# A change to a kernel

A Trainium2 kernel in raw Bass. Each change is traced through the code before it is run; then its result is given, and at the end why.

## The inputs

From the reference program:

~~~python
D_MODEL = 1024
BATCH = 1
SEQ = 256
DEPTH = 1
D_CONV = D_MODEL // 2
D_POOL = D_MODEL // 2
D_SC = D_MODEL // 2
CONV_A_K = 31
SC_K = 3
POOL_WINDOWS = (2, 4, 8, 16)
N_POOL_GROUPS = len(POOL_WINDOWS)
POOL_GROUP_DIM = D_POOL // N_POOL_GROUPS
POOL_OUT_DIM = D_MODEL // N_POOL_GROUPS
MAX_WINDOW = max(POOL_WINDOWS)
N_BRANCH = 3
PROJ_SPLITS = (D_CONV, 2 * D_CONV, 2 * D_CONV + D_POOL, 2 * D_CONV + D_POOL + D_SC,
               2 * D_CONV + D_POOL + 2 * D_SC, 2 * D_CONV + D_POOL + 3 * D_SC)
D_IN_PROJ = 2 * D_CONV + D_POOL + 3 * D_SC + N_BRANCH * D_MODEL
N_MEM = 256
XATTN_HEADS = 4
XATTN_HEAD_DIM = D_MODEL // XATTN_HEADS
MOE_GROUPS = 4
EXPERTS_PER_GROUP = 4
N_EXPERTS = MOE_GROUPS * EXPERTS_PER_GROUP
EXPERT_TOP_K = 2
D_EXPERT = D_MODEL // 4
EPS = 1e-6
DEPTH_2 = 2
N_MIXERS = 2
N_NSA_LAYERS = (DEPTH_2 + 1) // 2
N_DIFF_LAYERS = DEPTH_2 // 2
HEAD_DIM = 64
ROPE_DIM = HEAD_DIM // 4
ROPE_THETA = 500000.0
NSA_HEADS = D_MODEL // HEAD_DIM
def setup_inputs(seed=0):
    out = dict(first_inputs(seed))
    for name, value in second_inputs(seed + 1).items():
        if name != "x":
            out[name + "_2"] = value
    return out
def setup_inputs(seed=0):
    import zlib
    import numpy as np
    out = dict(_drawn_inputs(seed))
    spreads = {}
    factors = {'ln_a_g': 2.955,
     'ln_a_b': 2.871,
     'pool_scale': 4.573,
     'norm_x_g': 8.0,
     'norm_mem_g': 4.842,
     'b_rg': 8.0,
     'b_re': 8.0,
     'norm_f_g': 3.289,
     'ln_mix_g_2': 8.0,
     'ln_mlp_g_2': 2.886,
     'b_ada_2': 2.696,
     'nsa_b_gate_2': 8.0,
     'nsa_q_gain_2': 8.0,
     'nsa_k_gain_2': 8.0,
     'nsa_pe_k_2': 8.0,
     'nsa_pe_v_2': 3.385,
     'diff_q_gain_2': 8.0,
     'diff_k_gain_2': 8.0,
     'diff_lk1_2': 3.752,
     'diff_lq2_2': 8.0,
     'diff_lk2_2': 8.0,
     'diff_subln_g_2': 172.739}
    for name, (base, spread) in spreads.items():
        noise = np.random.default_rng([zlib.crc32(name.encode()), seed]).standard_normal(out[name].shape)
        drawn = base * np.exp(spread * noise) if base else spread * noise
        out[name] = __import__('jax').numpy.asarray(drawn.astype(out[name].dtype))
    for name, factor in factors.items():
        out[name] = (out[name] * factor).astype(out[name].dtype)
    return out
~~~

## The kernel

This version passes the check below. Parts that the changes do not touch are left out, as marked.

~~~python
from contextlib import ExitStack
import numpy as np
import concourse.bass as bass
from concourse import mybir
F32 = mybir.dt.float32
F32R = mybir.dt.float32r
BF16 = mybir.dt.bfloat16
I32 = mybir.dt.int32
ALU = mybir.AluOpType
ACT = mybir.ActivationFunctionType
AXX = mybir.AxisListType.X
P = 128
T = 256
D = 1024
KB = D // P
# ... lines 16 to 46 left out
def shape_constants():
    c = {}
    c["ident"] = np.eye(P, dtype=np.float32)
    c["ones"] = np.ones((P, P), np.float32)
# ... lines 51 to 91 left out
CONST = [("ident", P), ("ones", P), ("causal", P), ("rotate", P), ("halves", P), ("cmp_mask", 32),
# ... lines 93 to 98 left out
    src = {"mix_g": rows(a["norm_mix_g"][0]), "conv_b": rows(a["conv_a_b"][0]), "ln_g": rows(a["ln_a_g"][0]),
           "ln_b": rows(a["ln_a_b"][0]), "pool_s": rows(a["pool_scale"][0]), "x_g": rows(a["norm_x_g"][0]),
           "mem_g": rows(a["norm_mem_g"][0]), "ffn_g": rows(a["norm_ffn_g"][0]), "f_g": rows(a["norm_f_g"]),
           "mix2_g": a["ln_mix_g_2"].rearrange("l (b f) -> (l b) f", f=P),
           "mlp2_g": a["ln_mlp_g_2"].rearrange("l (b f) -> (l b) f", f=P),
           "conv_c": a["conv_c_w"][0].rearrange("k (b f) -> (k b) f", f=P), "cond": rows(a["c_2"][0]),
# ... lines 105 to 121 left out
class Turn:
# ... lines 123 to 125 left out
    def at(self, kind, n):
        return n if self.reg is None else self.reg * self.step[kind] + n
# ... lines 128 to 135 left out
def panel_plan(a):
# ... lines 137 to 154 left out
    add("w_o", [cols(a["w_o"][0], i * HID) for i in range(4)])
    add("x_q", [cols(a["w_xq"][0], i * HID) for i in range(4)])
    add("x_o", [cols(a["w_xo"][0], i * HID) for i in range(4)])
# ... lines 158 to 160 left out
    moe = [gate(0), up(0)]
    for e in range(EXPERTS - 1):
        moe += [gate(e + 1), up(e + 1), down(e)]
    add("moe", moe + [down(EXPERTS - 1)])
# ... lines 165 to 168 left out
    add("n_o", [cols(a["nsa_w_out_2"][0], i * HID) for i in range(4)])
# ... lines 170 to 180 left out
    add("d_o", [cols(a["diff_w_out_2"][0], i * HID) for i in range(4)])
    add("mlp1", mlp(1))
    return plan, first
def fill_plan():
    first, count, at = {}, {}, 0
    for name, n in (("x_t", 4), ("vecs", 1), ("mix_stat", 1), ("a_gate", 2), ("mem_t", 4), ("a_val", 2), ("mem_stat", 1),
                    ("c_x", 2), ("c_c", 2), ("c_b", 2), ("u_pool", 2), ("gates", 12), ("x_k", 4), ("ln_stat", 1), ("x_v", 2), ("lv_stat", 1),
                    ("x_v2", 2), ("c_out", 4), ("a_out", 4), ("pool_out", 4), ("w_o", 4), ("x_stat", 1),
                    ("x_q", 4), ("x_att", 2 * X_HEADS), ("x_o", 4), ("ffn_stat", 1), ("router", 1),
                    ("moe_head", 1), ("gate_rows", 8), ("moe_up0", 1), ("moe", 30), ("mod0", 1), ("f_stat", 1), ("n_stat", 1), ("n_q", 4),
                    ("n_kc", 1), ("n_vc", 1), ("n_ks", 1), ("n_vs", 1), ("n_kw", 1), ("n_vw", 1), ("n_gate", 1),
                    ("n_sums", 1), ("cmp_hid", 2), ("n_spread", 6), ("cmp_out", 1), ("n_rope", 4), ("cmp_stat", 1), ("n_rope2", 2),
                    ("cmp_score", 1), ("n_att_head", 4), ("cmp_turn", 2), ("n_att", 4 * HEADS - 4), ("n_o", 4), ("m0_stat", 1), ("mlp0", CHUNKS), ("mod1", 1),
                    ("d_stat", 1), ("d_q", 4), ("d_k", 4), ("d_sums", 1), ("d_v", 2), ("d_spread", 8),
                    ("d_v2", 1), ("d_rope", 4), ("d_v3", 1), ("d_rope2", 4), ("d_att", 3 * DIFF_HEADS), ("s_sums", 1), ("s_spread", 4), ("d_o", 4),
# ... lines 196 to 200 left out
def program(nc, a, out):
    plan, PN = panel_plan(a)
    FL, FL_N = fill_plan()
    ctx = ExitStack()
    with ctx:
# ... lines 206 to 208 left out
        NORMS = ("x", "ffn", "f", "n", "m0", "d", "m1")
        PER_NORM = {"squared": 4, "summed": 1, "scaled": 4, "hi": 4, "ready": 4}
        def shared(name):
# ... lines 212 to 214 left out
            before = [t for t in NORMS[:NORMS.index(tag)] if not (t == "f" and what in ("scaled", "hi", "ready"))]
            return "norm_" + what, PER_NORM[what] * len(before)
        def sig(name, n):
            return S(name), n + shared(name)[1]
        def S(name):
            name = shared(name)[0]
            if name not in sems:
                sems[name] = ctx.enter_context(nc.semaphore(name))
            return sems[name]
# ... lines 224 to 226 left out
        x_t = sb("x_t", [P, KB, T])
        h_hi = sb("h_hi", [P, KB, T], F32R)
        h_lo = sb("h_lo", [P, KB, T], F32R)
# ... lines 230 to 234 left out
        ident, ones = const["ident"], const["ones"]
# ... lines 236 to 241 left out
        norm = sb("norm", [P, 3, T])
# ... lines 243 to 245 left out
        router_w = sb("router_w", [P, KB, 20])
        router_b = sb("router_b", [P, 20])
        gate_w = sb("gate_w", [P, KB, 48])
        gate_b = sb("gate_b", [P, 48])
        lam_in = sb("lam_in", [P, 4, HD])
        mod = sb("mod", [P, 48])
        mod_g = sb("mod_g", [P, 16])
        gain2 = sb("gain2", [P, KB])
        cond = sb("cond", [P, KB])
# ... lines 255 to 257 left out
        def blk(i, n=1):
            return arena[:, i * T:(i + n) * T].rearrange("p (b t) -> p b t", b=n)
# ... lines 260 to 263 left out
        def bank(f):
            return ring[f % BANKS]
# ... lines 266 to 273 left out
        SQX, Q, X_P, X_PT = 40, 48, 0, 4
# ... lines 275 to 316 left out
        def moe_fill(e):
            return FL["moe_head"] if e == 0 else FL["moe"] + 2 * (e - 1)
        def up_fill(e):
            return FL["moe_up0"] if e == 0 else FL["moe"] + 2 * (e - 1) + 1
# ... lines 321 to 364 left out
        def drained_wait(eng, f):
            eng.wait_ge(S(f"drained{f % BANKS}"), f // BANKS + 1)
        block = ctx.enter_context(nc.Block())
        @block.sync
        def _(sp):
# ... lines 370 to 372 left out
            for name, per, source in (("gates", 4, gates_source), ("moe", 12, moe_source),
                                      ("mlp0", 8, mlp_source(0)), ("mlp1", 8, mlp_source(1))):
                head = {"gates": 0, "moe": 2, "mlp0": 1, "mlp1": 1}[name]
# ... lines 376 to 389 left out
        def _(pool):
# ... lines 391 to 401 left out
            for name, n in CONST:
                if name not in ("ident", "ones"):
# ... lines 404 to 461 left out
            pool.wait_ge(S("xo_ready"), 4)
            ada_loads(0)
            pool.wait_ge(S("no_ready"), 4)
# ... lines 465 to 467 left out
        def _(pe):
            turn = Turn()
            use = {"acc": 0}
            def mm(dst, lhs, rhs, start, stop, **kw):
                return nc.tensor.matmul(dst, lhs, rhs, start=start, stop=stop, **kw)
            def open_fill(f):
                if f >= BANKS:
                    pe.wait_ge(S(f"drained{f % BANKS}"), turn.at("bank", f // BANKS))
            def open_panel(p):
                pe.wait_ge(S("panel_split"), turn.at("panel", p + 1))
            def linear(p, f, nk, nb, hi, lo, ready=None, dst=None):
# ... lines 479 to 481 left out
                for b in range(nb):
                    if b % 2 == 0:
                        open_fill(f + b // 2)
                    o = bank(f + b // 2)[:, (b % 2) * T:(b % 2 + 1) * T]
                    for k in range(nk):
                        if ready and b == 0:
                            ready(k)
                        c = slice(b * P, (b + 1) * P)
                        mm(o, wh[:, k, c], hi(k), k == 0, False)
                        mm(o, wh[:, k, c], lo(k), False, False)
                        last = mm(o, wl[:, k, c], hi(k), False, k == nk - 1)
                last.then_inc(S("panel_done"), 1)
            def linear_rows(p, f, ready=None):
                open_panel(p)
                wh = w_hi[p % SPL][:].rearrange("p (k n) -> p k n", k=KB)
                wl = w_lo[p % SPL][:].rearrange("p (k n) -> p k n", k=KB)
                open_fill(f)
                for t in range(2):
                    o = bank(f)[:, t * T:(t + 1) * T]
                    for k in range(KB):
                        if ready and t == 0:
                            ready(k)
                        c = slice(t * P, (t + 1) * P)
                        mm(o, h_hi[:, k, c], wh[:, k, :], k == 0, False)
                        mm(o, h_hi[:, k, c], wl[:, k, :], False, False)
                        last = mm(o, h_lo[:, k, c], wh[:, k, :], False, k == KB - 1)
                last.then_inc(S("panel_done"), 1)
            def h_ready(sem):
                def ready(k):
# ... lines 511 to 520 stand in the diff
                for k in range(n):
                    if n < KB and k == 0:
                        pe.wait_ge(S(sem), 1)
                    elif n == KB and k % 2 == 0:
                        pe.wait_ge(*sig(sem, k // 2 + 1))
                    last = mm(bank(f)[:, 0:T], ones[:], src(k), k == 0, k == n - 1)
                last.then_inc(S(tag + "_summed"), 1)
            pe.wait_ge(S("ident_landed"), 16)
            def turn_rows(name, at0, sem):
                for i in range(4):
                    f = FL[name] + i
                    open_fill(f)
                    for b in range(2):
# ... lines 534 to 538 left out
            turn_rows("x_t", 0, "x_turned")
            pe.wait_ge(S("vecs_landed"), 16 * N_VEC_DMA)
            pe.wait_ge(S("gains_landed"), 16 * 2 * len(GAIN_ROWS))
            open_fill(FL["vecs"])
# ... lines 543 to 546 left out
            stats("mix", lambda k: blk(SQ + k)[:, 0], "mix_squared")
            full("a_gate", h_ready("mix_ready"))
            pe.wait_ge(S("mem_landed"), 16)
            turn_rows("mem_t", 2048, "mem_turned")
            full("a_val")
            stats("mem", lambda k: blk(SQ + k)[:, 0], "mem_squared")
            for name in ("c_x", "c_c", "c_b", "u_pool"):
                full(name)
            pe.wait_ge(S("consts_landed"), 16 * N_CONST_DMA)
            with pe.Fori(0, LOOP_TRIPS) as r:
                turn.reg, turn.step = r, {"panel": 4, "bank": 1}
                for j in range(4):
                    linear(PN["gates"] + j, FL["gates"] + j, KB, 2, lambda k: h_hi[:, k, :], lambda k: h_lo[:, k, :])
                turn.reg = None
            full("x_k", h_ready("mem_ready"))
            stats("ln", lambda k: blk(SIG, 4)[:, k], "conv_done", n=4)
            for i in range(4):
                linear_rows(PN["x_v"] + i, x_v_fill(i))
                if i == 1:
                    stats("lv", lambda k: blk(CX, 4)[:, k], "conv_squared", n=4)
# ... lines 567 to 569 left out
            pe.wait_ge(S("a_split"), 1)
            for i in range(2):
                linear(PN["a_out"] + i, FL["a_out"] + 2 * i, 4, 4, lambda k: h_hi[:, k, :], lambda k: h_lo[:, k, :])
            pe.wait_ge(S("p_split"), 1)
            p = PN["pool_out"]
            open_panel(p)
            for g in range(4):
                f = FL["pool_out"] + g
                open_fill(f)
                for b in range(2):
                    c = slice(g * 256 + b * P, g * 256 + (b + 1) * P)
                    o = bank(f)[:, b * T:(b + 1) * T]
                    mm(o, w_hi[p % SPL][:, c], h_hi[:, 4 + g, :], True, False)
# ... lines 583 to 590 stand in the diff
                open_fill(f)
                if h == 0:
                    for i in range(4):
                        drained_wait(pe, FL["x_q"] + i)
                for t in range(2):
                    for k in range(2):
                        last = mm(bank(f)[:, t * T:(t + 1) * T], blk(Q, 8)[:, 2 * h + k, t * P:(t + 1) * P],
                                  blk(KEYS, 8)[:, 2 * h + k, :], k == 0, k == 1)
                last.then_inc(S("x_scored"), 1)
            x_scores(0)
            x_scores(1)
            for h in range(X_HEADS):
                f = FL["x_att"] + t_fill(h, X_HEADS)
                open_fill(f)
# ... lines 605 to 608 left out
                                                   blk(X_P + 2 * (h % 2), 2)[:, t, m * P:(m + 1) * P], ident[:])
                last.then_inc(S("x_p_turned"), 1)
                if h + 2 < X_HEADS:
                    x_scores(h + 2)
                drained_wait(pe, f)
                vals = blk(VALS, 8).rearrange("p (t c) n -> p t (c n)", t=2)
                for d in range(2):
                    for m in range(2):
                        last = mm(acc[h][:, d * T:(d + 1) * T], vals[:, m, h * 256 + d * P:h * 256 + (d + 1) * P],
                                  blk(X_PT + 2 * (h % 2), 2)[:, m], m == 0, m == 1)
                last.then_inc(S("x_o_done"), 1)
            def pairs_ready(sem):
                def ready(k):
# ... lines 622 to 629 stand in the diff
            pe.wait_ge(S("small_landed"), 16 * N_SMALL_DMA)
            for t in range(2):
                for k in range(KB):
                    last = mm(bank(f)[:, t * 32:t * 32 + 20], blk(SQX, 8)[:, k, t * P:(t + 1) * P], router_w[:, k, :],
                              k == 0, k == KB - 1)
            last.then_inc(S("routed"), 1)
            ready = h_ready("ffn_ready")
            linear(PN["moe"], moe_fill(0), KB, 2, lambda k: h_hi[:, k, :], lambda k: h_lo[:, k, :], ready)
            pe.wait_ge(S("gates_made"), 1)
            for e in range(EXPERTS):
                f = FL["gate_rows"] + e // 2
                if e % 2 == 0:
                    open_fill(f)
                for t in range(2):
                    last = mm(bank(f)[:, (e % 2) * T + t * P:(e % 2) * T + (t + 1) * P],
# ... lines 645 to 647 left out
            linear(PN["moe"] + 1, up_fill(0), KB, 2, lambda k: h_hi[:, k, :], lambda k: h_lo[:, k, :])
            def open_sums():
                for k in range(4):
                    mm(acc[k][:], zero_b[:, 0:P], zero_b[:], True, False, skip_group_check=True)
            def down(p, slot, last_one=False):
# ... lines 653 to 655 left out
                for b in range(KB):
                    o = acc[b // 2][:, (b % 2) * T:(b % 2 + 1) * T]
                    c = slice(b * P, (b + 1) * P)
                    for k in range(2):
                        i = 2 * slot + k
                        mm(o, wh[:, k, c], e_hi[:, i, :], False, False, skip_group_check=True)
                        mm(o, wh[:, k, c], e_lo[:, i, :], False, False, skip_group_check=True)
                        last = mm(o, wl[:, k, c], e_hi[:, i, :], False, last_one and k == 1, skip_group_check=True)
                last.then_inc(S("panel_done"), 1)
            def expert_step(e):
                p = PN["moe"] + 2 + 3 * e
                for i in range(2):
                    linear(p + i, moe_fill(e + 1) + i, KB, 2, lambda k: h_hi[:, k, :], lambda k: h_lo[:, k, :])
# ... lines 669 to 679 left out
            down(PN["moe"] + 3 * EXPERTS - 1, (EXPERTS - 1) % 2, True)
            def modulation(l):
                f = FL[f"mod{l}"]
                open_fill(f)
                pe.wait_ge(S("ada_used"), 32 * (l + 1))
                for j in range(48):
                    last = mm(bank(f)[:, j:j + 1], flat(ADA, j * P, P), ones[:, 0:1], True, True)
                last.then_inc(S("mod_summed"), 1)
            modulation(0)
            stats("f", lambda k: blk(SQX, 8)[:, k], "f_squared")
            stats("n", lambda k: blk(SQ_N, 8)[:, k], "n_squared")
            full("n_q", h_ready("n_ready"))
            full("n_kc")
            full("n_vc")
            full("n_ks")
            linear_rows(PN["n_vs"], FL["n_vs"])
            full("n_kw")
            linear_rows(PN["n_vw"], FL["n_vw"])
            f = FL["n_gate"]
            open_fill(f)
            for t in range(2):
                for k in range(KB):
                    c = slice(t * P, (t + 1) * P)
                    mm(bank(f)[:, t * 48:(t + 1) * 48], h_hi[:, k, c].bitcast(F32), gate_w[:, k, :], k == 0, False)
                    last = mm(bank(f)[:, t * 48:(t + 1) * 48], h_lo[:, k, c].bitcast(F32), gate_w[:, k, :],
                              False, k == KB - 1)
            last.then_inc(S("n_gated"), 1)
            def row_sums(name, blocks, sq, sem, width=32, table="sum_rows"):
                f = FL[name]
                open_fill(f)
                for b in range(blocks):
                    sem(b)
                    last = mm(bank(f)[0:width, 0:T], const[table][:, b * width:(b + 1) * width], sq(b), b == 0,
# ... lines 713 to 720 left out
            for i, (z, w1, pe0) in enumerate(((Z_K, CK1, 96), (Z_V, CV1, 112))):
                f = FL["cmp_hid"] + i
                open_fill(f)
# ... lines 724 to 726 left out
                for j in range(16):
                    mm(bank(f)[:, 0:60], w[:, j, :], zv[:, :, 2 * j:2 * j + STRIDE * (NC - 1) + 1:STRIDE], j == 0, j == 15)
                for j in range(16):
                    last = mm(bank(f)[:, 60:61], w[:, j, :], vec[:, 2, pe0 + j:pe0 + j + 1], j == 0, j == 15)
                last.then_inc(S("cmp_hidden"), 1)
            def spread(name, pairs, sem, rows=32, table=None, width=P):
                tab = table
                pe.wait_ge(S(sem), 1)
                for j in range(pairs):
                    f = FL[name] + j
                    open_fill(f)
                    for i in range(2):
                        last = mm(bank(f)[:, i * T:(i + 1) * T], tab[0:rows, (2 * j + i) * P:(2 * j + i + 1) * P],
                                  norm[0:rows, 2, :], True, True)
                    last.then_inc(S("spread_" + name), 1)
            def rotate(name, j, src, sem):
                f = rope_fill(name, j)
                open_fill(f)
                pe.wait_ge(S(sem), j + 1)
                mm(bank(f)[:], const["rotate"][:], src, True, True).then_inc(S("rotated_" + name), 1)
# ... lines 747 to 749 left out
            open_fill(f)
            pe.wait_ge(S("cmp_silu"), 1)
            mm(bank(f)[:, 0:60], flat(CK2, 0, P), hid_k, True, True)
            for g in range(GROUPS):
                src = hid_v8[:, g].rearrange("p r n -> p (r n)")
                last = mm(bank(f)[:, 64 + g * HD:64 + (g + 1) * HD], src, flat(CK2, P, HD), True, True)
# ... lines 756 to 761 left out
            open_fill(f)
            pe.wait_ge(S("cmp_squared"), 1)
            mm(bank(f)[:, 0:60], const["halves"][:], k_sq, True, True).then_inc(S("summed_cmp"), 1)
# ... lines 765 to 769 left out
            open_fill(f)
            for t in range(2):
                w = HEADS * NC
                mm(bank(f)[:, t * w:(t + 1) * w], ident_b[:],
                   cmp_b[:, t * 16:t * 16 + NC].unsqueeze(1).to_broadcast([P, HEADS, NC]), True, False)
                for b in range(HEADS // 2):
                    last = mm(bank(f)[:, t * w + 2 * b * NC:t * w + 2 * (b + 1) * NC],
# ... lines 777 to 779 left out
            def pair_scores(f, q, keys):
                open_fill(f)
                for t, c0 in ((0, 0), (1, P)):
                    mm(bank(f)[:, c0:c0 + (t + 1) * P], q[:, t * P:(t + 1) * P], keys[:, 0:(t + 1) * P], True, False)
                    last = mm(bank(f)[:, c0 + t * P:c0 + (t + 1) * P], ident_b[:], causal_b[:], False, True)
# ... lines 785 to 790 left out
            def turn_pair(f, src):
                open_fill(f)
# ... lines 793 to 799 left out
            for t in range(2):
                f = FL["cmp_turn"] + t
                open_fill(f)
# ... lines 803 to 807 left out
                drained_wait(pe, FL["cmp_turn"] + t)
            for h in range(HEADS):
                pe.wait_ge(S("n_probs"), h + 1)
                turn_pair(n_t_fill(h), n_p(h, 0))
                turn_pair(n_t_fill(h) + 1, n_p(h, 1)).then_inc(S("n_turned"), 1)
                if h + 2 < HEADS:
                    n_scores(h + 2)
                o, b, g, i = (h % 2) * HD, h // 2, h // 4, h % 4
                for br in range(2):
                    drained_wait(pe, n_t_fill(h) + br)
                    v = blk((N_VS, N_VW)[br], 2)
                    dst = acc[h // 4][o:o + HD, (b % 2) * T:(b % 2 + 1) * T]
                    mm(dst, v[:, 0, g * HD:(g + 1) * HD], n_pt(h, br)[:, 0:T], br == 0, False)
# ... lines 821 to 830 stand in the diff
                    p = PN[name] + 1 + 2 * c
                    linear(p, FL[name] + c + 1, KB, 2, hi, lo)
                    pe.wait_ge(S("chunk_split"), turn.at("step", CHUNKS * l + c + 1))
                    down(p + 1, c % 2)
                open_sums()
                with pe.Fori(0, LOOP_TRIPS) as r:
                    turn.reg, turn.step = r, {"panel": 2 * LOOP_STEPS, "bank": 1, "step": LOOP_STEPS}
                    for c in range(LOOP_STEPS):
                        chunk_step(c)
                    turn.reg = None
                for c in range(LOOP_STEPS * LOOP_TRIPS, CHUNKS - 1):
                    chunk_step(c)
                pe.wait_ge(S("chunk_split"), CHUNKS * (l + 1))
# ... lines 844 to 846 left out
            stats("d", lambda k: blk(SQX, 8)[:, k], "d_squared")
            full("d_q", h_ready("d_ready"))
            full("d_k")
# ... lines 850 to 869 left out
            for h in range(DIFF_HEADS):
                pe.wait_ge(S("d_probs"), h + 1)
                turn_pair(d_t_fill(h), d_p(h, 0)).then_inc(S("d_turned"), 1)
                if h + 2 < DIFF_HEADS:
                    d_scores(h + 2)
                drained_wait(pe, d_t_fill(h))
                dst = acc[h // 2][:, (h % 2) * T:(h % 2 + 1) * T]
                v = vals[:, :, h * P:(h + 1) * P]
                mm(dst[:, 0:P], v[:, 0], d_pt(h)[:, 0:P], True, True)
                mm(dst[:, P:T], v[:, 0], d_pt(h)[:, P:T], True, False)
                mm(dst[:, P:T], v[:, 1], d_pt(h)[:, T:T + P], False, True).then_inc(S("d_o_done"), 1)
            def sq_s_ready(b):
                pe.wait_ge(S("s_squared"), b // 2 + 1)
# ... lines 883 to 889 stand in the diff
                f = FL["out_t"] + n
                open_fill(f)
                pe.wait_ge(S("mlp_added"), 4 + 2 * (c + 1))
                for j in range(4):
                    last = nc.tensor.transpose(bank(f)[:, j * P:(j + 1) * P], x_t[:, 4 * c + j, t * P:(t + 1) * P], ident[:])
                last.then_inc(S("out_turned"), 1)
        @block.scalar
        def _(act):
            turn = Turn()
            made = {"hi": 0}
            def func(dst, src, fn, **kw):
                return nc.scalar.activation(dst, src, fn, **kw)
            def ahead(p):
                while made["hi"] < min(p + SPL, LIMIT):
                    q = made["hi"]
                    r = q // RAW + 1
                    act.wait_ge(S(f"raw_landed{q % RAW}"), 16 * r if turn.reg is None
                                else turn.reg * (16 * turn.step["panel"] // RAW) + 16 * r)
                    if q >= SPL:
                        act.wait_ge(S("panel_done"), turn.at("panel", q - SPL + 1))
                    n = plan[q].shape[1] * plan[q].shape[2]
                    func(w_hi[q % SPL][:, 0:n], raw[q % RAW][:, 0:n], ACT.Copy).then_inc(S("hi_made"), 1)
                    made["hi"] += 1
            def take(name, i, dst, fn=ACT.Copy, src=None, **kw):
                p, f = PN[name] + i, FL[name] + i
# ... lines 915 to 922 stand in the diff
            def high_parts(tag, hh, src, shift=None):
                for j in range(KB // 2):
                    act.wait_ge(*sig(tag + "_scaled", j + 1))
                    if shift is None:
                        func(hh[:, 2 * j:2 * j + 2, :], src[:, 2 * j:2 * j + 2], ACT.Copy).then_inc(S(tag + "_hi"), 1)
                    else:
# ... lines 929 to 938 stand in the diff
            def root(tag, n=D):
                act.wait_ge(*sig(tag + "_summed", 1))
                root_of(FL[tag + "_stat"], n)
            act.dma_start(const["ones"][:], a["k_ones"]).then_inc(S("ones_landed"), 16)
            for i, (row, src) in enumerate(VEC_SOURCES(a)):
                part, at = divmod(row, P)
                act.dma_start(vec_in[at:at + src.shape[0], part, 0:src.shape[1]], src).then_inc(S("vecs_landed"), 16)
            act.wait_ge(S("ones_landed"), 16)
            act.wait_ge(S("pads"), 1)
            squares_of("mix", x_t[:], blk(SQ, 8), lambda j: drained_wait(act, FL["x_t"] + j))
            ahead(1 - SPL)
            root("mix")
            ahead(2 - SPL)
# ... lines 952 to 957 left out
            squares_of("mem", blk(MEM_T, 8), blk(SQ, 8), lambda j: drained_wait(act, FL["mem_t"] + j))
# ... lines 959 to 999 left out
            root("lv", 512)
            ahead(PN["x_v"] + 2)
            for b in range(4):
                act.wait_ge(S("ln_scaled"), b + 1)
                func(blk(CX, 4)[:, b], blk(SIG, 4)[:, b], ACT.Silu, bias=vcol("ln_b", b)).then_inc(S("a_silu"), 1)
            take_x_v(2)
            take_x_v(3)
            act.wait_ge(S("a_silu"), 4)
            func(h_hi[:, 0:4, :], blk(CX, 4), ACT.Copy).then_inc(S("a_hi"), 1)
            act.wait_ge(S("p_done"), 1)
            func(h_hi[:, 4:8, :], u_pad[:, :, 16:16 + T], ACT.Copy).then_inc(S("p_hi"), 1)
            ahead(PN["w_o"])
# ... lines 1012 to 1019 stand in the diff
            def x_exp(h):
                f = FL["x_att"] + s_fill(h, X_HEADS)
                act.wait_ge(S("x_max"), h + 1)
                for t in range(2):
                    last = func(blk(X_P + 2 * (h % 2), 2)[:, t], bank(f)[:, t * T:(t + 1) * T], ACT.Exp,
                                bias=stat[:, 4 * h + t:4 * h + t + 1], accum_out=stat[:, 4 * h + 2 + t:4 * h + 3 + t])
                last.then_inc(S(f"drained{f % BANKS}"), 1)
            def x_o_hi(h):
                act.wait_ge(S("x_o_done"), h + 1)
                func(h_hi[:, 2 * h:2 * h + 2, :].rearrange("p b t -> p (b t)"), acc[h][:], ACT.Copy).then_inc(S("xo_hi"), 1)
            x_exp(0)
            x_exp(1)
            for h in range(X_HEADS):
                f = FL["x_att"] + t_fill(h, X_HEADS)
                act.wait_ge(S("x_p_turned"), h + 1)
                if h >= 2:
                    act.wait_ge(S("x_o_done"), h - 1)
                func(blk(X_PT + 2 * (h % 2), 2), bank(f)[:], ACT.Copy).then_inc(S(f"drained{f % BANKS}"), 1)
                if h >= 1:
                    x_o_hi(h - 1)
# ... lines 1040 to 1047 stand in the diff
            func(route[:, :, 36:40], route[:, :, 32:36], ACT.Exp).then_inc(S("expert_exp"), 1)
            func(cond[:], vec[:, 0, VEC["cond"]:VEC["cond"] + KB], ACT.Silu).then_inc(S("cond_made"), 1)
            hid = lambda i: flat(HID_T, i * 512, 512)
            def expert_silu(e, p):
                f = moe_fill(e)
                act.wait_ge(S("panel_done"), turn.at("panel", p + 1))
                func(hid(e % 2), bank(f)[:], ACT.Silu).then_inc(S(f"drained{f % BANKS}"), 1)
            def expert_hi(e):
                act.wait_ge(S("act_made"), turn.at("step", e + 1))
                func(e_hi[:, 2 * (e % 2):2 * (e % 2) + 2, :].rearrange("p b t -> p (b t)"), hid(2 + e % 2), ACT.Copy)\
                    .then_inc(S("act_hi"), 1)
            def expert_step(e):
                p = PN["moe"] + 2 + 3 * e
# ... lines 1061 to 1065 left out
            expert_silu(0, PN["moe"])
            ahead(PN["moe"] + 1)
# ... lines 1068 to 1071 left out
            ahead(PN["moe"] + 2)
# ... lines 1073 to 1082 left out
            squares_of("f", x_t[:], blk(SQX, 8), lambda j: act.wait_ge(S("moe_added"), j + 1))
            for b in range(KB):
                last = func(blk(SQ_N, 8)[:, b], x_t[:, b, :], ACT.Square, scale=vcol("f_g", b))
# ... lines 1086 to 1098 left out
            func(norm[:, 1, :], norm[:, 0, :], ACT.Sqrt, bias=eps[:]).then_inc(S("n_root_made"), 1)
            high_parts("n", h_hi, blk(SQX, 8), lambda b: mod[:, b:b + 1])
# ... lines 1101 to 1105 left out
            act.wait_ge(*sig("n_ready", 4))
# ... lines 1107 to 1131 left out
            ahead(PN["n_o"])
# ... lines 1133 to 1181 left out
                func(pt_cmp[:, :, t * P:(t + 1) * P], bank(f)[:].rearrange("p (g t) -> p g t", g=4), ACT.Copy)\
                    .then_inc(S(f"drained{f % BANKS}"), 1)
            for h in range(HEADS):
                act.wait_ge(S("n_turned"), h + 1)
                if h >= 2:
                    act.wait_ge(S("n_o_done"), h - 1)
                for i in range(2):
                    f = n_t_fill(h) + i
                    func(n_pt(h, i), bank(f)[:, 0:3 * P], ACT.Copy).then_inc(S(f"drained{f % BANKS}"), 1)
                if h % 4 == 1 and h > 4:
                    out_hi(h // 4 - 1, "n_o_done", h - 1, "no_hi")
                if h + 2 < HEADS:
                    n_exp(h + 2)
# ... lines 1195 to 1202 stand in the diff
                    func(hid(c % 2), bank(f)[:], ACT.Relu).then_inc(S(f"drained{f % BANKS}"), 1)
                    ahead(p + 1)
                    act.wait_ge(S(f"drained{f % BANKS}"), turn.at("bank", f // BANKS + 1))
                    s = slice(2 * (c % 2), 2 * (c % 2) + 2)
                    func(e_hi[:, s, :].rearrange("p b t -> p (b t)"), hid(c % 2), ACT.Square).then_inc(S("chunk_hi"), 1)
                def chunk_step(c):
                    p = PN[name] + 1 + 2 * c
                    chunk_act(c + 1, p)
                    ahead(p + 2)
                chunk_act(0, PN[name])
                with act.Fori(0, LOOP_TRIPS) as r:
                    turn.reg, turn.step = r, {"panel": 2 * LOOP_STEPS, "bank": 1, "step": LOOP_STEPS}
                    for c in range(LOOP_STEPS):
# ... lines 1216 to 1220 left out
            mlp(0, "n_o")
# ... lines 1222 to 1226 left out
            norm_act("d", lambda j: act.wait_ge(S("mlp_added"), j + 1), shift=lambda b: mod[:, b:b + 1])
# ... lines 1228 to 1244 left out
            ahead(PN["d_o"])
# ... lines 1246 to 1248 left out
            def d_out(k):
# ... lines 1250 to 1252 left out
                func(blk(SQX + 2 * k, 2), o, ACT.Square).then_inc(S("s_squared"), 1)
# ... lines 1254 to 1270 left out
            mlp(1, "d_o")
        @block.vector
        def _(dve):
# ... lines 1274 to 1277 left out
            def ahead(p):
                while made["lo"] < min(p + SPL, LIMIT):
                    q = made["lo"]
                    dve.wait_ge(S("hi_made"), turn.at("panel", q + 1))
                    n = plan[q].shape[1] * plan[q].shape[2]
                    tt(w_lo[q % SPL][:, 0:n], raw[q % RAW][:, 0:n], w_hi[q % SPL][:, 0:n].bitcast(F32), ALU.subtract)\
                        .then_inc(S("panel_split"), 1)
                    made["lo"] += 1
# ... lines 1286 to 1291 left out
            def inverse(tag):
                drained_wait(dve, FL[tag + "_stat"])
                chain.did(nc.vector.reciprocal(norm[:, 2, :], norm[:, 1, :]))
            def scaled(tag, src, dst, gain, nb=KB):
                inverse(tag)
                chain.settle()
                for b in range(nb):
                    last = stt(dst(b), src(b), gain(b), norm[:, 2, :], ALU.mult, ALU.mult)
                    if b % 2:
                        last.then_inc(S(tag + "_scaled"), 1)
            def split_norm(tag, gain, shift=None, mid=SQX, row=None):
                if row is None:
# ... lines 1304 to 1306 left out
                def low(j):
                    dve.wait_ge(*sig(tag + "_hi", j + 1))
                    s = slice(2 * j, 2 * j + 2)
                    if shift is None:
                        last = tt(h_lo[:, s, :], blk(mid, 8)[:, s], h_hi[:, s, :].bitcast(F32), ALU.subtract)
                    else:
                        for b in (2 * j, 2 * j + 1):
                            last = stt(h_lo[:, b, :], blk(mid, 8)[:, b], shift(b), h_hi[:, b, :].bitcast(F32),
                                       ALU.add, ALU.subtract)
                    last.then_inc(S(tag + "_ready"), 1)
                for j in range(KB // 2):
                    for b in (2 * j, 2 * j + 1):
                        last = stt(blk(mid, 8)[:, b], x_t[:, b, :], gain(b), norm[:, row, :], ALU.mult, ALU.mult)
# ... lines 1320 to 1322 left out
                low(KB // 2 - 1)
            def lows(src, hi, lo, sem_hi, sem_ready, shift=None, nb=KB):
                for j in range(nb // 2):
                    s = slice(2 * j, 2 * j + 2)
                    dve.wait_ge(*sig(sem_hi, j + 1))
                    if shift is None:
                        tt(lo[:, s, :], src[:, s], hi[:, s, :].bitcast(F32), ALU.subtract).then_inc(S(sem_ready), 1)
                    else:
                        for b in (2 * j, 2 * j + 1):
                            last = stt(lo[:, b, :], src[:, b], shift(b), hi[:, b, :].bitcast(F32), ALU.add, ALU.subtract)
                        last.then_inc(S(sem_ready), 1)
            for i in range(4):
                f = FL["x_t"] + i
                dve.wait_ge(S("x_turned"), i + 1)
                drains(nc.vector.tensor_copy(x_t[:, 2 * i:2 * i + 2, :].rearrange("p b t -> p (b t)"), bank(f)[:]), f)
# ... lines 1338 to 1344 left out
            drained_wait(dve, FL["x_t"] + 3)
# ... lines 1346 to 1394 left out
            def add_tap(tap, r=None):
                for b in range(4):
                    chain.eng.wait_ge(chain.sem, turn.at("chain", chain.n - 3))
                    if r is None:
# ... lines 1399 to 1422 left out
            drains(ts(norm[:, 0, :], bank(f)[:, 0:T], 1.0 / 512, None, ALU.mult), f)
            drained_wait(dve, f)
            tt(y, y, norm[:, 0:1, :].to_broadcast([P, 4, T]), ALU.subtract).then_inc(S("conv_centred"), 1)
# ... lines 1426 to 1431 left out
            for b in range(4):
                stt(y[:, b], y[:, b], vcol("ln_g", b), norm[:, 2, :], ALU.mult, ALU.mult).then_inc(S("ln_scaled"), 1)
# ... lines 1434 to 1452 left out
            def merged_low(j):
                dve.wait_ge(S("merged_hi"), j + 1)
                s = slice(2 * j, 2 * j + 2)
                tt(h_lo[:, s, :], m[:, s], h_hi[:, s, :].bitcast(F32), ALU.subtract).then_inc(S("merged_ready"), 1)
# ... lines 1457 to 1470 left out
            ahead(PN["w_o"])
            def residual(name, scale=None, last_sem=None):
                for i in range(4):
                    f = FL[name] + i
                    done(name, i)
                    xs = x_t[:, 2 * i:2 * i + 2, :].rearrange("p b t -> p (b t)")
                    if scale is None:
                        drains(tt(xs, bank(f)[:], xs, ALU.add), f)
                    else:
                        for b in (2 * i, 2 * i + 1):
                            ins = stt(x_t[:, b, :], bank(f)[:, (b % 2) * T:(b % 2 + 1) * T], scale(b), x_t[:, b, :],
                                      ALU.mult, ALU.add)
                        drains(ins, f)
            residual("w_o")
            drained_wait(dve, FL["w_o"] + 3)
            split_norm("x", lambda b: vcol("x_g", b))
            ahead(PN["x_q"] + 3)
            ahead(PN["x_o"])
# ... lines 1489 to 1501 left out
            def x_o_lo(h):
                dve.wait_ge(S("xo_hi"), h + 1)
                tt(h_lo[:, 2 * h:2 * h + 2, :].rearrange("p b t -> p (b t)"), acc[h][:],
                   h_hi[:, 2 * h:2 * h + 2, :].rearrange("p b t -> p (b t)").bitcast(F32), ALU.subtract)\
                    .then_inc(S("xo_ready"), 1)
            x_max(0)
            x_max(1)
            x_norm(0)
            x_norm(1)
            for h in range(X_HEADS):
                if h + 2 < X_HEADS:
                    x_max(h + 2)
                if h >= 1:
                    x_o_lo(h - 1)
                if h + 2 < X_HEADS:
                    x_norm(h + 2)
            x_o_lo(X_HEADS - 1)
            residual("x_o")
            ahead(PN["moe"])
            drained_wait(dve, FL["x_o"] + 3)
            split_norm("ffn", lambda b: vcol("ffn_g", b))
            def step(ins):
                chain.did(ins)
                chain.settle()
            def over4(v):
                return v.to_broadcast([P, 2, 4])
            slot = const["slot_id"][:].unsqueeze(1).to_broadcast([P, 2, 4])
            def first_max(src, hot, m, c):
                step(nc.vector.tensor_reduce(m, src, AXX, ALU.max))
                step(tt(c, src, over4(m), ALU.is_lt))
                step(stt(c, c, 4.0, slot, ALU.mult, ALU.add))
                step(nc.vector.tensor_reduce(R(68, 1), c, AXX, ALU.min))
                step(tt(hot, slot, over4(R(68, 1)), ALU.is_equal))
            R = lambda i, n: route[:, :, i:i + n]
            dve.wait_ge(S("routed"), 1)
            dve.wait_ge(S("small_landed"), 16 * N_SMALL_DMA)
# ... lines 1538 to 1568 left out
            def ada(l, n):
                g = 32 * l + n
                land = g // 2 + 1
                dve.wait_ge(S(f"ada_landed{n % 2}"), 16 * land if turn.reg is None
# ... lines 1573 to 1577 left out
                s = cond[:, k:k + 1] if turn.reg is None else cond[:, bass.ds(turn.reg * 2 + k, 1)]
                stt(dst, flat(ADA_RAW, (n % 2) * ADA_W, ADA_W), s, dst, ALU.mult, ALU.add).then_inc(S("ada_used"), 1)
            def expert_act(e, p):
# ... lines 1581 to 1583 left out
                row = rows[:, e * T:(e + 1) * T] if turn.reg is None \
# ... lines 1585 to 1598 left out
            def expert_step(e):
                p = PN["moe"] + 2 + 3 * e
# ... lines 1601 to 1607 left out
            ahead(PN["moe"] + 1)
# ... lines 1609 to 1614 left out
            ahead(PN["moe"] + 2)
            expert_act(0, PN["moe"] + 1)
# ... lines 1617 to 1626 left out
            dve.wait_ge(S("panel_done"), PN["moe"] + 3 * EXPERTS)
            for k in range(4):
                xs = x_t[:, 2 * k:2 * k + 2, :].rearrange("p b t -> p (b t)")
                tt(xs, acc[k][:], xs, ALU.add).then_inc(S("moe_added"), 1)
            def modulation(l):
                f = FL[f"mod{l}"]
                dve.wait_ge(S("mod_summed"), l + 1)
                drains(tt(mod[:], bank(f)[:, 0:48], vec[:, 2, 48 * l:48 * l + 48], ALU.add), f)
                drained_wait(dve, f)
                for i, (sc, name) in enumerate(((8, "mix2_g"), (32, "mlp2_g"))):
                    g = vec[:, 0, VEC[name] + 8 * l:VEC[name] + 8 * l + 8]
                    chain.did(stt(mod_g[:, 8 * i:8 * i + 8], mod[:, sc:sc + 8], 1.0, g, ALU.add, ALU.mult))
# ... lines 1639 to 1643 left out
            dve.wait_ge(*sig("n_summed", 1))
            drains(stt(norm[:, 0, :], bank(f)[:, 0:T], 1.0 / D, norm[:, 2, :], ALU.mult, ALU.mult), f)
            drained_wait(dve, f)
            tt(norm[:, 0, :], norm[:, 0, :], norm[:, 2, :], ALU.mult).then_inc(S("n_mean"), 1)
            chain.did(tt(gain2[:], mod_g[:, 0:8], vec[:, 0, VEC["f_g"]:VEC["f_g"] + 8], ALU.mult))
            dve.wait_ge(S("n_root_made"), 1)
            step(nc.vector.reciprocal(norm[:, 0, :], norm[:, 1, :]))
            chain.did(tt(norm[:, 0, :], norm[:, 0, :], norm[:, 2, :], ALU.mult))
            split_norm("n", lambda b: gain2[:, b:b + 1], lambda b: mod[:, b:b + 1], row=0)
            for b in range(KB):
                last = stt(x_t[:, b, :], x_t[:, b, :], vcol("f_g", b), norm[:, 2, :], ALU.mult, ALU.mult)
# ... lines 1655 to 1657 left out
            ang, turns, t1 = norm[:, 0, :], norm[:, 1, :], norm[:, 2, :]
# ... lines 1659 to 1679 left out
            ahead(PN["n_o"])
# ... lines 1681 to 1694 left out
            nc.vector.reciprocal(norm[0:32, 2, :], norm[0:32, 1, :]).then_inc(S("n_inverse"), 1)
# ... lines 1696 to 1791 left out
            for h in range(HEADS):
# ... lines 1793 to 1795 left out
                if h % 4 == 1 and h > 4:
                    out_lo(h // 4 - 1, "no_hi", "no_ready")
            out_lo(3, "no_hi", "no_ready")
            residual("n_o", scale=lambda b: mod[:, 16 + b:17 + b])
            def mlp(l, before):
                name = f"mlp{l}"
                drained_wait(dve, FL[before] + 3)
                split_norm(f"m{l}", lambda b: mod_g[:, 8 + b:9 + b], lambda b: mod[:, 24 + b:25 + b])
# ... lines 1804 to 1839 left out
                for b in range(KB):
                    last = stt(x_t[:, b, :], acc[b // 2][:, (b % 2) * T:(b % 2 + 1) * T], mod[:, 40 + b:41 + b],
                               x_t[:, b, :], ALU.mult, ALU.add)
                    if b % 2:
                        last.then_inc(S("mlp_added"), 1)
            mlp(0, "n_o")
# ... lines 1846 to 1853 left out
            split_norm("d", lambda b: mod_g[:, b:b + 1], lambda b: mod[:, b:b + 1])
# ... lines 1855 to 1863 left out
            nc.vector.reciprocal(norm[0:32, 2, :], norm[0:32, 1, :]).then_inc(S("d_inverse"), 1)
# ... lines 1865 to 1875 left out
            ahead(PN["d_o"])
# ... lines 1877 to 1903 left out
            nc.vector.reciprocal(norm[0:8, 2, :], norm[0:8, 1, :]).then_inc(S("s_inverse"), 1)
# ... lines 1905 to 1909 left out
            lows(blk(D_Q, 8), h_hi, h_lo, "so_hi", "so_ready")
            residual("d_o", scale=lambda b: mod[:, 16 + b:17 + b])
            mlp(1, "d_o")
# ... lines 1913 to 1916 left out
INPUTS = ["x", "mem", "norm_mix_g", "w_in", "conv_a_w", "conv_a_b", "ln_a_g", "ln_a_b", "w_a_out", "w_pool_grp",
          "pool_scale", "conv_c_w", "w_c_out", "w_o", "norm_x_g", "norm_mem_g", "w_xq", "w_xkv", "w_xo", "norm_ffn_g",
# ... lines 1919 to 1939 left out
~~~

## The check

Each version is built for the chip and then run in the instruction-level simulator with its race detector on. The run must end, and the outputs must be finite and agree with the reference within bounds. A version can fail by a data race, a semaphore race, a deadlock, NaN or inf, wrong values, a read of memory that it has not written, or a refusal by the build. The simulator fills memory that was never written with NaN and refuses most reads of bytes that still belong to an earlier tile.

## Change 1, to the kernel above

~~~diff
--- before.py
+++ after.py
@@ -511,10 +511,23 @@
                     if k % 2 == 0:
                         pe.wait_ge(*sig(sem, k // 2 + 1))
                 return ready
-            def full(name, ready=None):
+            def full(name, ready=None, norm=None):
                 for i in range(FL_N[name]):
                     linear(PN[name] + i, FL[name] + i, KB, 2, lambda k: h_hi[:, k, :], lambda k: h_lo[:, k, :],
                            ready if i == 0 else None)
+                    if norm and i:
+                        stat_pair(norm, i - 1)
+                if norm:
+                    stat_pair(norm, FL_N[name] - 1)
+            def stat_pair(tag, j, src=lambda k: blk(SQX, 8)[:, k]):
+                f = FL[tag + "_stat"]
+                if j == 0:
+                    open_fill(f)
+                pe.wait_ge(*sig(tag + "_squared", j + 1))
+                for k in (2 * j, 2 * j + 1):
+                    last = mm(bank(f)[:, 0:T], ones[:], src(k), k == 0, k == KB - 1)
+                if j == KB // 2 - 1:
+                    last.then_inc(S(tag + "_summed"), 1)
             def stats(tag, src, sem, n=KB):
                 f = FL[tag + "_stat"]
                 open_fill(f)
@@ -583,8 +596,7 @@
                     mm(o, w_hi[p % SPL][:, c], h_lo[:, 4 + g, :], False, False)
                     last = mm(o, w_lo[p % SPL][:, c], h_hi[:, 4 + g, :], False, True)
             last.then_inc(S("panel_done"), 1)
-            full("w_o", h_ready("merged_ready"))
-            stats("x", lambda k: blk(SQX, 8)[:, k], "x_squared")
+            full("w_o", h_ready("merged_ready"), norm="x")
             full("x_q", h_ready("x_ready"))
             def x_scores(h):
                 f = FL["x_att"] + s_fill(h, X_HEADS)
@@ -622,8 +634,7 @@
                     if k % 2 == 0:
                         pe.wait_ge(*sig(sem, k // 2 + 1))
                 return ready
-            full("x_o", pairs_ready("xo_ready"))
-            stats("ffn", lambda k: blk(SQX, 8)[:, k], "ffn_squared")
+            full("x_o", pairs_ready("xo_ready"), norm="ffn")
             f = FL["router"]
             open_fill(f)
             pe.wait_ge(*sig("ffn_scaled", 4))
@@ -821,10 +832,9 @@
                     mm(dst[:, P:T], v[:, 1, g * HD:(g + 1) * HD], n_pt(h, br)[:, T:T + P], False, False)
                 mm(dst, blk(V_CMP)[32 * i:32 * i + NC, 0, g * HD:(g + 1) * HD], pt_cmp[32 * i:32 * i + NC, g, :], False, True)\
                     .then_inc(S("n_o_done"), 1)
-            full("n_o", pairs_ready("no_ready"))
+            full("n_o", pairs_ready("no_ready"), norm="m0")
             def mlp(l):
                 name = f"mlp{l}"
-                stats(f"m{l}", lambda k: blk(SQX, 8)[:, k], f"m{l}_squared")
                 hi, lo = (lambda k: h_hi[:, k, :]), (lambda k: h_lo[:, k, :])
                 linear(PN[name], FL[name], KB, 2, hi, lo, h_ready(f"m{l}_ready"))
                 def chunk_step(c):
@@ -883,7 +893,7 @@
             row_sums("s_sums", 8, lambda b: blk(SQX, 8)[:, b], sq_s_ready, width=8, table="sum_heads")
             pe.wait_ge(S("s_table_landed"), 16)
             spread("s_spread", 4, "s_inverse", rows=8, table=flat(D_HEADS, 0, 8 * P))
-            full("d_o", pairs_ready("so_ready"))
+            full("d_o", pairs_ready("so_ready"), norm="m1")
             mlp(1)
             for n in range(4):
                 c, t = divmod(n, 2)
@@ -915,8 +925,10 @@
                 ahead(p)
                 act.wait_ge(S("panel_done"), turn.at("panel", p + 1))
                 return func(dst, bank(f)[:] if src is None else src, fn, **kw).then_inc(S(f"drained{f % BANKS}"), 1)
-            def squares_of(tag, src, sq, ready):
+            def squares_of(tag, src, sq, ready, before=None):
                 for j in range(KB // 2):
+                    if before is not None and j < KB // 2:
+                        ahead(before + j)
                     ready(j)
                     func(sq[:, 2 * j:2 * j + 2], src[:, 2 * j:2 * j + 2], ACT.Square).then_inc(S(tag + "_squared"), 1)
                 func(note[:, 15:16], ones[:, 0:1], ACT.Sqrt)
@@ -929,10 +941,12 @@
                         for b in (2 * j, 2 * j + 1):
                             last = func(hh[:, b, :], src[:, b], ACT.Identity, bias=shift(b))
                         last.then_inc(S(tag + "_hi"), 1)
-            def norm_act(tag, ready, shift=None):
-                squares_of(tag, x_t[:], blk(SQX, 8), ready)
+            def norm_act(tag, ready, shift=None, before=None):
+                squares_of(tag, x_t[:], blk(SQX, 8), ready, before)
                 root(tag)
                 high_parts(tag, h_hi, blk(SQX, 8), shift)
+                if before is not None:
+                    ahead(before + KB // 2)
             def root_of(f, n, rows=P):
                 func(norm[0:rows, 1, :], bank(f)[0:rows, 0:T], ACT.Sqrt, scale=1.0 / n, bias=eps[0:rows])\
                     .then_inc(S(f"drained{f % BANKS}"), 1)
@@ -1012,8 +1026,7 @@
             for j in range(4):
                 act.wait_ge(S("merged"), j + 1)
                 func(h_hi[:, 2 * j:2 * j + 2, :], blk(MERGED, 8)[:, 2 * j:2 * j + 2], ACT.Copy).then_inc(S("merged_hi"), 1)
-            ahead(PN["x_q"])
-            norm_act("x", lambda j: drained_wait(act, FL["w_o"] + j))
+            norm_act("x", lambda j: drained_wait(act, FL["w_o"] + j), before=PN["w_o"])
             for i in range(4):
                 take("x_q", i, blk(Q, 8)[:, 2 * i:2 * i + 2], ACT.Copy, scale=(D // X_HEADS) ** -0.5)
             ahead(PN["x_o"])
@@ -1040,8 +1053,7 @@
                 if h + 2 < X_HEADS:
                     x_exp(h + 2)
             x_o_hi(X_HEADS - 1)
-            ahead(PN["moe"])
-            norm_act("ffn", lambda j: drained_wait(act, FL["x_o"] + j))
+            norm_act("ffn", lambda j: drained_wait(act, FL["x_o"] + j), before=PN["x_o"])
             act.wait_ge(S("group_logits"), 1)
             func(route[:, :, 24:28], route[:, :, 20:24], ACT.Exp).then_inc(S("group_exp"), 1)
             act.wait_ge(S("expert_logits"), 1)
@@ -1195,8 +1207,8 @@
             out_hi(3, "n_o_done", HEADS, "no_hi")
             def mlp(l, before, last_norm=False):
                 name = f"mlp{l}"
-                ahead(PN[name])
-                norm_act(f"m{l}", lambda j: drained_wait(act, FL[before] + j), shift=lambda b: mod[:, 24 + b:25 + b])
+                norm_act(f"m{l}", lambda j: drained_wait(act, FL[before] + j), shift=lambda b: mod[:, 24 + b:25 + b],
+                         before=PN[before])
                 def chunk_act(c, p):
                     f = FL[name] + c
                     act.wait_ge(S("panel_done"), turn.at("panel", p + 1))
~~~

### Trace

1. The hunks in order.
- PE `full` gains `norm`, and `stat_pair` is new. It touches the `*_stat` ring bank, blocks SQX..SQX+7, `*_squared` and `*_summed`.
- PE `w_o` drops `stats("x")` and passes `norm="x"`.
- PE `x_o` does the same for "ffn".
- PE `n_o` and `mlp` do the same for "m0". The `stats` call inside `mlp` goes.
- PE `d_o` gets "m1".
- ACT `squares_of` gains `before` and calls `ahead(before + j)` ahead of square j. It touches `w_hi`, `raw`, `hi_made` and `panel_done`.
- ACT `norm_act` passes `before` on, and calls `ahead(before + 4)` after `high_parts`.
- ACT drops `ahead(PN["x_q"])`, `ahead(PN["moe"])` and `ahead(PN[name])` in front of the norms, and passes `before=PN["w_o"]`, `PN["x_o"]` or `PN[before]`.
- The vector engine's code is not in the diff.

2. PE order in `full("w_o", ..., norm="x")`. With `FL_N` = 4 the sequence is: linear 0, linear 1, pair 0, linear 2, pair 1, linear 3, pair 2, pair 3. The matmuls of pair 0 have k = 0,1 (start at k=0), pair 1 k = 2,3, pair 2 k = 4,5, pair 3 k = 6,7 (stop at k=7). One increment of `x_summed` follows k=7, which agrees with `PER_NORM["summed"]` = 1. The parameter `norm` shadows the SBUF tensor only inside `full`, where the tensor is not used. `stat_pair` is bound before the first call that passes `norm`.

3. Can the split stat group lose its partial sum to the linears between its pairs? The Trainium skill's PSUM page says a first matmul clears bits over its own 2 KiB bank only, on the quadrants it writes. `x_stat` is fill `w_o`+4. Fills `w_o`+2 and `w_o`+3 differ from it by 2 and 1 in the ring, so they share its bank only if BANKS is 1 or 2. `ring` stands beside four `acc` banks; its size is in left-out lines. With a ring of four, `x_stat` takes the bank of `w_o`+0, and `open_fill` waits for that bank's drain. The DVE read of `w_o`+0 has then finished, so no bank is shared while in use.

4. Can pair 0 of "x" wait for ever? It waits for `x_squared` 1. ACT issues `ahead(PN["w_o"])`, which the earlier `ahead(PN["w_o"])` has already satisfied, then waits for the drain of `w_o`+0. The DVE drain follows `done("w_o", 0)`, whose body is left out; it must at least wait for PE's first panel. PE has issued that panel before the pair. For j=1, `ahead(w_o+1)` converts panel `w_o`+SPL after `panel_done` ≥ `w_o`+1, also already met. For j=3 the last panel converted is `w_o`+3+SPL-1 = `x_q`+SPL-2. No cycle appears in these lines.

5. Are the squares now written too early? ACT writes SQX+0,1 after the drain of `w_o`+0, where it used to wait until every `w_o` panel was done. By that drain, linear 0 has consumed all eight k, so `merged_ready` reached 4 and every DVE read of `MERGED` had finished. The writes into `x_t` blocks 2i, 2i+1 by later residual steps are disjoint from the blocks squared at j. `high_parts` overwrites `h_hi` only after `x_summed`, which comes from a PE matmul after the last `w_o` linear; that page says matmuls complete in program order. These accesses close.

6. Next, the wait of the DVE before `split_norm("x")`. The DVE lines are `residual("w_o")`, `drained_wait(dve, FL["w_o"] + 3)`, `split_norm("x", ...)`, and only then `ahead(PN["x_q"] + 3)`. Nothing printed there asks for panel `x_q`+SPL-1 before the scaled blocks are produced. ACT gets `x_scaled`, runs `high_parts`, then `ahead(w_o + 4)`, which is `ahead(x_q)` because `x_q` is added right after `w_o`. This norm closes on the printed lines.

7. The same question for "ffn". The DVE lines differ:
`residual("x_o")`
`ahead(PN["moe"])`
`drained_wait(dve, FL["x_o"] + 3)`
`split_norm("ffn", ...)`.
The DVE `ahead(p)` runs while `made["lo"] < min(p + SPL, LIMIT)`, and for each q waits `hi_made` ≥ q+1. So `ahead(PN["moe"])` cannot return until `hi_made` ≥ `moe`+SPL. It stands before `split_norm`.

8. What ACT has made by that time. Write X for `PN["x_o"]`; "moe" is added after the four `x_o` panels, so `PN["moe"]` is at least X+4. The lines between are left out, and a larger value would only raise the demand.
- Before attention ACT ran `ahead(PN["x_o"])`, so `hi_made` = X+SPL.
- The attention loop on ACT has `x_exp`, turned copies and `x_o_hi`, with no `ahead` in the lines shown.
- `squares_of` now gives `ahead(X)`, `ahead(X+1)`, `ahead(X+2)`, `ahead(X+3)`. After j=3, `hi_made` = X+3+SPL, which is `moe`+SPL-1 for moe = X+4.
- Then `root("ffn")` waits for `ffn_summed`.
- Then `high_parts` begins with `act.wait_ge(*sig("ffn_scaled", 1))`.
- Only after `high_parts` stands `ahead(before + KB // 2)` = `ahead(X+4)`, which would raise `hi_made` to `moe`+SPL.
The `LIMIT` clip does not help: the many moe and later panels lie beyond, unless SPL were huge.

9. Is `ffn_scaled` obtainable otherwise? Its increments come from `split_norm`, on the DVE, behind `ahead(PN["moe"])`. With SPL = 2 as an example and X = 100: ACT stops at `hi_made` = 105 waiting for a scaled pair. DVE needs q = 105, so `hi_made` ≥ 106, before it scales anything. Only ACT increments `hi_made`. Each engine therefore waits on the other. The old order had ACT run `ahead(PN["moe"])` before `norm_act`, giving 106 before any wait on `ffn_scaled`; the removed line was the one that fed the DVE.

10. Could PE or a semaphore's earlier counts satisfy the wait? `sig` for "ffn" adds 4 × 1 for "x", so the ACT wait is `norm_scaled` ≥ 5, while "x" produced exactly 4. PE finishes the `x_o` pairs and `ffn_summed`, then waits at the router for `ffn_scaled` 4. It supplies neither missing increment.

11. The remaining places. For m0 and m1, DVE `mlp` goes from `drained_wait` straight to `split_norm`, with no `ahead` between, so the "ffn" cycle does not recur on the printed lines. The stat fills m0 and d follow the printed plan; the m1 entry is left out. SQX users before `n_o` and `d_o` are partly left out, and this does not affect the earlier stop.

12. Weighing. The interleaved accumulation and the early squares hold on the lines shown. The first fault met is certain on every schedule: DVE in `ahead(PN["moe"])` waits for `hi_made`, ACT in `high_parts("ffn")` waits for `ffn_scaled`, and each increment stands behind the other's wait. The forecast is a deadlock at the norm before the experts.

Verdict before the run: it deadlocks (chance of passing: 4 in 100).

### Result

The version deadlocked.

~~~text
DeadlockException: Deadlock detected!
simulate(): machine quiescent with 10 timeline(s) still parked — deadlock:
  Core 0: ACT waits for DVE, DVE waits for ACT.
  The program has branches, so an instruction said to be still to come may never run.
  Core 0: ACT is stuck at I-9073 (Activation, kernel.py:911): norm_scaled (Sem152) is 4 and must be >= 5. DVE I-10917 (TensorScalarPtr, kernel.py:1331) would add 1, but comes 4 instructions after I-10911, where DVE is stuck; 19 more instructions would add to it.
  Core 0: DVE is stuck at I-10911 (TensorTensor, kernel.py:1295): hi_made (Sem202) is 52 and must be >= 53. ACT I-9082 (Activation, kernel.py:911) would add 1, but comes 5 instructions after I-9073, where ACT is stuck; 82 more instructions would add to it.
  Core 0: PE is stuck at I-3091 (EventSemaphore, just before kernel.py:472): norm_scaled (Sem152) is 4 and must be >= 8. DVE I-10917 (TensorScalarPtr, kernel.py:1331) would add 1, but comes 4 instructions after I-10911, where DVE is stuck; 19 more instructions would add to it.
  Core 0: PL is stuck at I-12520 (FusedRegOps, just before kernel.py:443): ada_used (Sem122) is 0 and mu
~~~

## Trying a fix

Steps 7 to 9 found it. ACT holds at norm_scaled 4, needing 5; DVE holds in ahead(PN["moe"]) at hi_made 52, needing 53; PE's wait for 8 follows. The late ahead(before + KB // 2) must precede high_parts; moving it there serves all four norms. The PL line is cut.

~~~diff
--- before.py
+++ after.py
@@ -945,7 +945,7 @@
                 squares_of(tag, x_t[:], blk(SQX, 8), ready, before)
                 root(tag)
-                high_parts(tag, h_hi, blk(SQX, 8), shift)
                 if before is not None:
                     ahead(before + KB // 2)
+                high_parts(tag, h_hi, blk(SQX, 8), shift)
             def root_of(f, n, rows=P):
                 func(norm[0:rows, 1, :], bank(f)[0:rows, 0:T], ACT.Sqrt, scale=1.0 / n, bias=eps[0:rows])\
~~~

The moved call needs panel_done for the fourth projection panel, which the last residual drain already implies, and root needs only PE's last pair. hi_made then reaches 53 before ACT asks for a scaled pair, so DVE can proceed. Total panel counts stay the same. The remaining risk is a race of the early squares with a left-out user of SQX before n_o or d_o, or a bank conflict at a later norm. Chance of passing: 82 in 100.

The patched version passed the check.

The pass confirms that the new order breaks the cycle and that the check finds no second fault behind it; the patched version was not run on a chip. The patch cures the fault. "must precede `high_parts`" is too strong: DVE's `ahead(PN["moe"])` behind `split_norm` would also break the cycle. The patch puts ACT's last conversion in front of its `high_parts` at all four norms, though the printed lines need that order at "ffn" alone.

## Why change 1 failed

The rule comes from the code and the message: two in-order streams each wait for an increment that stands later in the other. Before the change ACT ran `ahead(PN["moe"])` in front of `norm_act("ffn", ...)`, so DVE's matching call was supplied before ACT waited for any scaled pair. A chip would hang too, since the Trainium skill's page "Debugging Trainium Hangs" names unsatisfiable semaphore waits as a cause of hangs; it was not run there.

The trace in hindsight. Steps 7 to 9 decided it, and hold. The example in step 9 has the same shortfall of one as the message. Step 8 rested on left-out lines for `PN["moe"]` = X+4, and that gap fits it; ACT's attention loop is printed whole, between the kernel and the diff, and has no `ahead`. Step 3 left the ring size open and step 4 the body of `done`; the pass of the patched version, which keeps the interleaved sums and the early squares, makes both harmless in the simulator. For m0 and m1 that pass shows no fault, but it does not test step 11 alone, since the patch moves the call there too.

To carry over. When work that raises a semaphore on one engine is moved behind a wait for another engine, check that the other engine does not need that count before it gives the increment that the first engine waits for.
